# A change to a kernel

A Trainium2 kernel in raw Bass for eight cores. Each change is traced through the code before it is run; then its result is given, and at the end why.

## The inputs

From the reference program:

~~~python
D_MODEL = 1024
BATCH = 32
SEQ = 256
DEPTH = 1
DEC_BATCH = 2
DEC_SEQ = 1024
GRID_W = 64
D_A = 512
N_HEADS_A = 4
HEAD_A = D_A // N_HEADS_A
N_DIRS = 2
D_B = 512
N_POOL_GROUPS = 4
POOL_GROUP = D_B // N_POOL_GROUPS
POOL_WINDOWS = (2, 4, 8, 16)
D_FF = -(-8 * D_MODEL // (3 * 256)) * 256
CHUNK = 32
EPS = 1e-6
SPLITS = [D_A, 2 * D_A, 3 * D_A, 4 * D_A, 5 * D_A, 5 * D_A + D_B, 5 * D_A + D_B + D_MODEL]
IN_COLS = 5 * D_A + D_B + 2 * D_MODEL
def setup_inputs(seed: int = 0) -> dict:
    key = jax.random.key(seed)
    ks = jax.random.split(key, 20)
    nrm = lambda k, shape, scale: jax.random.normal(k, shape, jnp.float32) * scale
    return {
        'x_prompt': nrm(ks[0], (BATCH, SEQ, D_MODEL), 1.0),
        'x_sample': nrm(ks[1], (DEC_BATCH, DEC_SEQ, D_MODEL), 1.0),
        'state_hgrn': nrm(ks[2], (DEC_BATCH, DEPTH, N_DIRS, N_HEADS_A, HEAD_A, HEAD_A), 0.5),
        'c': nrm(ks[3], (DEC_BATCH, D_MODEL), 1.0),
        'c_ctx': nrm(ks[4], (D_MODEL,), 1.0),
        'w_ada': nrm(ks[5], (DEPTH, D_MODEL, 6 * D_MODEL), D_MODEL ** -0.5),
        'b_ada': nrm(ks[6], (DEPTH, 6 * D_MODEL), 0.02),
        'norm1_g': 1.0 + nrm(ks[7], (DEPTH, D_MODEL), 0.05),
        'w_in': nrm(ks[8], (DEPTH, D_MODEL, IN_COLS), D_MODEL ** -0.5),
        'hgrn_lb_logits': nrm(ks[9], (DEPTH + 1, N_DIRS, D_A), 0.5),
        'hgrn_norm_g': 1.0 + nrm(ks[10], (DEPTH, D_A), 0.05),
        'w_branch_a': nrm(ks[11], (DEPTH, D_A, D_MODEL), D_A ** -0.5),
        'pool_w': nrm(ks[12], (DEPTH, N_POOL_GROUPS, POOL_GROUP, POOL_GROUP), POOL_GROUP ** -0.5),
        'pool_scale': 1.0 + nrm(ks[13], (DEPTH, D_B), 0.05),
        'w_branch_b': nrm(ks[14], (DEPTH, D_B, D_MODEL), D_B ** -0.5),
        'w_out': nrm(ks[15], (DEPTH, D_MODEL, D_MODEL), D_MODEL ** -0.5),
        'norm2_g': 1.0 + nrm(ks[16], (DEPTH, D_MODEL), 0.05),
        'w_ffn_in': nrm(ks[17], (DEPTH, D_MODEL, 2 * D_FF), D_MODEL ** -0.5),
        'w_ffn_out': nrm(ks[18], (DEPTH, D_FF, D_MODEL), D_FF ** -0.5),
        'final_g': 1.0 + nrm(ks[19], (D_MODEL,), 0.05),
    }
~~~

## The kernel

This version passes the check below. Parts that the changes do not touch are left out, as marked.

~~~python
import collections
import numpy as np
import ml_dtypes
import concourse.bass as bass
import concourse.mybir as mybir
from concourse.bass_utils import run_bass_kernel_spmd
F32 = mybir.dt.float32
BF16 = mybir.dt.bfloat16
AF = mybir.ActivationFunctionType
ALU = mybir.AluOpType
D = 1024
KC = 8
T = 1280
NT = 10
D_A = 512
D_FF = 2816
FC = 22
IN_COLS = 5120
EPS = 1e-6
CH = 64
NCH = 20
TGS = [(0, 512, 0), (512, 512, 0), (1024, 256, 1)]
N_CORES = 8
SLOT = 4096
def _pool_consts():
    wins = (2, 4, 8, 16)
    p1 = np.zeros((4, 256, 256), np.float32)
    i1 = np.zeros((4, 256), np.float32)
    t = np.arange(256)
    for g, w in enumerate(wins):
        lo = np.clip(t - w // 2, 0, 255)
        hi = np.clip(t + w // 2 - 1, 0, 255)
        for tt in range(256):
            p1[g, tt, lo[tt]:hi[tt] + 1] = 1.0
            cnt = hi[tt] - lo[tt] + 1
            p1[g, tt, tt] -= cnt
            i1[g, tt] = 1.0 / cnt
    p2 = np.zeros((4, 1024, 1024), np.float32)
    i2 = np.zeros((4, 1024), np.float32)
    r = np.arange(16)
    c = np.arange(64)
    for g, w in enumerate(wins):
        rlo, rhi = np.clip(r - w // 2, 0, 15), np.clip(r + w // 2 - 1, 0, 15)
        clo, chi = np.clip(c - w // 2, 0, 63), np.clip(c + w // 2 - 1, 0, 63)
        blk = p2[g].reshape(16, 64, 16, 64)
        for rr in range(16):
            for cc in range(64):
                blk[rr, cc, rlo[rr]:rhi[rr] + 1, clo[cc]:chi[cc] + 1] = 1.0
                cnt = (rhi[rr] - rlo[rr] + 1) * (chi[cc] - clo[cc] + 1)
                blk[rr, cc, rr, cc] -= cnt
                i2[g, rr * 64 + cc] = 1.0 / cnt
    return p1, i1, p2, i2
def _scan_consts():
    s = np.arange(128)[:, None]
    t = np.arange(128)[None, :]
    same = (s // CH) == (t // CH)
    mf = (same & (s <= t)).astype(np.float32)
    mb = (same & (s >= t)).astype(np.float32)
    mf = np.tile(mf, (1, 4))
    mb = np.tile(mb, (1, 4))
    rmask = np.ones((128, 512), np.float32)
    rmask[:, ::CH] = 0.0
    return mf, mb, rmask
def _colT(v, n):
    return np.ascontiguousarray(np.asarray(v, np.float32).reshape(n, 128).T)
def tg_of(i):
    return 0 if i < 4 else (1 if i < 8 else 2)
def plan():
    order = []
    def gate_parts(hh):
        yield [("zog", hh)]
        yield [("proj", hh, 0, 0), ("proj", hh, 0, 1), ("proj", hh, 0, 2)]
        for tg in range(3):
            nxt = tg < 2
            yield [("gA", hh, tg)]
            yield ([("proj", hh, tg + 1, 0)] if nxt else []) + [("gB", hh, tg)]
            yield ([("proj", hh, tg + 1, 1)] if nxt else []) + [("gC", hh, tg)]
            yield ([("proj", hh, tg + 1, 2)] if nxt else []) + [("gD", hh, tg)]
            yield [("gE", hh, tg)]
            yield [("gF", hh, tg)]
        for dr in range(2):
            for part in range(2):
                yield [("tr", hh, dr, part)]
    def scan_parts(hh):
        for step in range(NCH):
            yield [("st", hh, step, 0), ("st", hh, step, 1)]
        for tg in range(3):
            yield [("out", hh, tg)]
    order += [("ada", 0), ("rms", 0, 0), ("ada", 1), ("ada", 2), ("rms", 0, 1), ("ada", 3), ("mod", 0, 0), ("rms", 0, 2),
              ("mod", 0, 1), ("mod", 0, 2)]
    order += [("v", i) for i in range(NT)]
    for part in gate_parts(0):
        order += part
    for hh in range(4):
        a = list(scan_parts(hh))
        b = list(gate_parts(hh + 1)) if hh < 3 else []
        for i in range(max(len(a), len(b))):
            order += a[i] if i < len(a) else []
            order += b[i] if i < len(b) else []
        if hh < 3:
            order.append(("ada", 4 + hh))
    order += [("zp", i) for i in range(NT)]
    order.append(("ada", 7))
    for g in range(4):
        order += [("p1", g, tg) for tg in range(3)] + [("p2", g, tg) for tg in range(3)]
    for n_ in range(8):
        order += [("mrg", n_, tg) for tg in range(3)]
        if n_ < 2:
            order.append(("ada", 8 + n_))
    order += [("wo", n2, tg) for n2 in range(8) for tg in range(3)]
    for tg in range(3):
        order += [("rms", 1, tg), ("mod", 1, tg)]
    for j in range(FC):
        order += [("ff", j, tg) for tg in range(3)]
        if j in (1, 3):
            order.append(("ada", 10 + j // 2))
    order += [("fo", n2, tg) for n2 in range(8) for tg in range(3)]
    for tg in range(3):
        order += [("rms", 2, tg), ("fin", tg)]
    return order
PSUM_OF = {"ada": 1, "rms": 1, "v": 1, "zp": 1, "zog": 3, "proj": 1, "tr": 1, "st": 1, "out": 4, "p1": 1,
           "p2": 1, "mrg": 4, "wo": 1, "ff": 2, "fo": 1}
POOL_OF = {"st": "st", "zog": "g", "proj": "g", "tr": "o", "out": "o"}
BANKS = {"st": (0, 1), "g": (2, 3, 4, 5), "o": (6, 7), "all": tuple(range(8))}
def psum_plan(order):
    turn = {"st": 0, "g": 0, "o": 0, "all": 0}
    full, held, tiles = 0, {}, {}
    for it in order:
        for sub in range(PSUM_OF.get(it[0], 0)):
            pool = POOL_OF.get(it[0], "all")
            b = BANKS[pool][turn[pool] % len(BANKS[pool])]
            turn[pool] += 1
            full += 1
            tiles[(it, sub)] = (b, full, held.get(b))
            held[b] = (it, sub)
    return tiles
def rank_of(order):
    seen, rank = collections.Counter(), {}
    for it in order:
        seen[it[0]] += 1
        rank[it] = seen[it[0]]
    return rank
ORDER = plan()
TILES = psum_plan(ORDER)
N = rank_of(ORDER)
FIRSTS = [(hh, step, dr) for hh in range(4) for step in range(0, NCH, 4) for dr in range(2)]
def build_nc():
    from contextlib import ExitStack
    nc = bass.Bass("TRN2", target_bir_lowering=False)
    def din(name, shape, dt=F32):
        return nc.dram_tensor(name, list(shape), dt, kind="ExternalInput").ap()
    x_d = din("x", [128, KC, T])
    cT_d = din("cT", [128, 16])
    s0_d = din("s0", [5, 2, 4, 128, 128])
    flags_d = din("flags", [128, 10])
    poolA_d = din("poolA", [4, 1024, 1024], BF16)
    poolB_d = din("poolB", [4, 256, 256], BF16)
    invc_d = din("invc", [4, T])
    mf_d = din("mf", [128, 512], BF16)
    mb_d = din("mb", [128, 512], BF16)
    rmask_d = din("rmask", [128, 512])
    idb_d = din("idb", [128, 128], BF16)
    w_ada_d = din("w_ada", [12, 128, KC * 512])
    b_adaT_d = din("b_adaT", [128, 48])
    n1gT_d = din("n1gT", [128, 8])
    n2gT_d = din("n2gT", [128, 8])
    fgT_d = din("fgT", [128, 8])
    w_v_d = din("w_v", [128, KC * 512])
    w_head_d = din("w_head", [4, 128, 4 * KC * 128])
    w_zp_d = din("w_zp", [128, KC * 512])
    w_mrg_d = din("w_mrg", [8, 128, 2 * KC * 128 + 2 * 512])
    lb0T_d = din("lb0T", [128, 8])
    lb1T_d = din("lb1T", [128, 8])
    hngT_d = din("hngT", [128, 4])
    poolw_d = din("poolw", [4, 128, 128])
    pscT_d = din("pscT", [128, 4])
    wout_d = din("wout", [2, 128, KC * 512])
    wffin_d = din("wffin", [11, 128, 4 * KC * 128])
    wffout_d = din("wffout", [8, 128, FC * 128])
    y_d = nc.dram_tensor("y", [128, KC, T], F32, kind="ExternalOutput").ap()
    st_d = nc.dram_tensor("st", [5, 2, 4, 128, 128], F32, kind="ExternalOutput").ap()
    stack = ExitStack()
    with stack:
        ARENA = 212800
        arena = nc.alloc_sbuf_tensor("arena", [128, ARENA // 4], F32)
        base = nc.lookup_mloc(arena).addr
        off = [0]
        def at(name, shape, dt, where):
            return nc.alloc_sbuf_tensor_at(name, list(shape), dt, offset=base + where)
        def alloc(name, shape, dt):
            nbytes = int(np.prod(shape[1:])) * (4 if dt == F32 else 2)
            where = off[0]
            off[0] += (nbytes + 31) // 32 * 32
            assert off[0] <= ARENA, (name, off[0])
            return at(name, shape, dt, where)
        xT = alloc("xT", [128, KC, T], F32)
        hT = alloc("hT", [128, KC, T], BF16)
        ring = alloc("ring", [128, 2, SLOT], BF16)
        identb = alloc("identb", [128, 128], BF16)
        onesb = alloc("onesb", [128, 128], BF16)
        mfm = alloc("mfm", [128, 512], BF16)
        mbm = alloc("mbm", [128, 512], BF16)
        rmask = alloc("rmask", [128, 512], F32)
# ... lines 204 to 227 left out
        obT = alloc("obT", [128, 4, T], BF16)
        ktokB = at("ktokB", [128, 2, 2, NT, 128], BF16, o_ob)
        R0 = off[0]
        qk = alloc("qk", [128, 2, 4, T], BF16)
        vtok = alloc("vtok", [128, NT, 512], BF16)
        zogs = alloc("zogs", [128, 2, T], BF16)
        ktok = alloc("ktok", [128, 2, 2, NT, 128], BF16)
        sbf = alloc("sbf", [128, 2, NCH, 128], BF16)
        csc = alloc("csc", [128, 2, 2, NCH], F32)
        ctmp = alloc("ctmp", [128, 8], F32)
        Xb = alloc("Xb", [128, 2, 2, 128], F32)
        carry = alloc("carry", [128, 2, 128], F32)
        s0t = alloc("s0t", [128, 2, 2, 128], F32)
        sct = alloc("sct", [128, 2, 512], BF16)
        off[0] = max(off[0], R0 + FC * T * 2)
        q32 = alloc("q32", [128, 2, 512], F32)
        LFt = alloc("LFt", [128, 2, 2, 520], F32)
        KKt = alloc("KKt", [128, 2, 2, 512], BF16)
        SGt = alloc("SGt", [128, 2, 2, 512], F32)
        BBt = alloc("BBt", [128, 2, 512], F32)
        pstr = at("pstr", [128, 2, 8 * 1024 + 2 * 256], BF16, R0)
        zpool = at("zpool", [128, NT, 512], BF16, R0 + 34816)
        invb = at("invb", [128, 3, 512], F32, R0 + 45056)
        pmT = at("pmT", [128, 3, 512], BF16, R0 + 51200)
        mergedT = at("mergedT", [128, KC, T], BF16, R0)
        sg32 = at("sg32", [128, 2, 512], F32, R0 + 20480)
        m1 = at("m1", [128, 2, 512], F32, R0 + 24576)
        actT = at("actT", [128, FC, T], BF16, R0)
        banks = [nc.alloc_psum_tensor("ps%d" % i, [128, 512], F32) for i in range(8)]
        def sem(name):
            return stack.enter_context(nc.semaphore(name))
        d_small, d_x = sem("d_small"), [sem("d_x%d" % i) for i in range(3)]
        d_w = [sem("d_w0"), sem("d_w1")]
        d_pa, d_pb = [sem("d_pa0"), sem("d_pa1")], [sem("d_pb0"), sem("d_pb1")]
        d_inv = [sem("d_inv%d" % i) for i in range(3)]
        d_s0 = [[sem("d_s0_%d%d" % (a, b)) for b in range(2)] for a in range(2)]
        d_st, d_y = [sem("d_st0"), sem("d_st1")], sem("d_y")
        t_full, t_sq = sem("t_full"), sem("t_sq")
        a_lb, a_sc, a_sq, a_rs, a_h, a_v, a_zp = [
            sem("a_" + s) for s in ("lb", "sc", "sq", "rs", "h", "v", "zp")]
        a_zog, a_q, a_sg, a_lf, a_cs, a_es, a_el, a_kt = [
            sem("a_" + s) for s in ("zog", "q", "sg", "lf", "cs", "es", "el", "kt")]
        a_osq, a_ors, a_ob, a_gate, a_ff = [sem("a_" + s) for s in ("osq", "ors", "ob", "gate", "ff")]
        v_set, v_lbd, v_om, v_mod, v_G, v_nt, v_v, v_zp = [
            sem("v_" + s) for s in ("set", "lbd", "om", "mod", "G", "nt", "v", "zp")]
        v_bb, v_ct, v_qq, v_kt, v_cz, v_in, v_S, v_car = [
            sem("v_" + s) for s in ("bb", "ct", "qq", "kt", "cz", "in", "S", "car")]
        v_sc, v_on, v_oa, v_pm, v_m, v_mg, v_act, v_res, v_fin = [
            sem("v_" + s) for s in ("sc", "on", "oa", "pm", "m", "mg", "act", "res", "fin")]
        p_z, p_sq, p_kk, p_kd, p_sb = [sem("p_" + s) for s in ("z", "sq", "kk", "kd", "sb")]
        ORDER_OF = {k: [it for it in ORDER if it[0] == k] for k in ("rms", "out")}
        def full(it, sub):
            return TILES[(it, sub)][1]
        def ps_of(it, sub):
            return banks[TILES[(it, sub)][0]]
        def sb_before(hh, step, dr, back):
            q = NCH * hh + step - back
            return N[("st", q // NCH, q % NCH, dr)]
        def freed(it, sub):
            kind, n = it[0], N[it]
            if kind in ("v", "zp"):
                a, v = (a_v, v_v) if kind == "v" else (a_zp, v_zp)
                return (v if it[1] % 2 == 0 else a), it[1] // 2 + 1
            if kind == "proj":
                u = 3 * it[1] + it[2]
                return (a_q, u + 1) if it[3] == 0 else (a_sg, 2 * u + it[3])
            if kind == "tr":
                return (a_kt if it[2] == 0 else v_kt), 2 * (2 * it[1] + it[3] + 1)
            return {
                "ada": ((v_mod, n),), "rms": ((a_rs, 2 * n - 1),),
                "zog": tuple((a_zog, 3 * n - 2 + s) for s in range(3)), "st": ((v_S, n),),
                "out": ((v_sc, 2 * n - 1), (v_sc, 2 * n), (v_on, n), (a_ors, 2 * n - 1)),
                "p1": ((v_pm, n),), "p2": ((a_ob, n),),
                "mrg": ((a_gate, 2 * n - 1), (a_gate, 2 * n), (v_m, 2 * n - 1), (v_m, 2 * n)),
                "wo": ((v_res, n),), "fo": ((v_res, 24 + n),), "ff": ((a_ff, n), (v_act, n)),
            }[kind][sub]
        block = stack.enter_context(nc.Block())
        wblocks, wb_of = [], {}
        def add_block(key, src):
            wb_of[key] = len(wblocks)
            wblocks.append(src)
        for b in range(4):
            add_block(("ada", b), w_ada_d[b])
        add_block("v", w_v_d)
        for h_ in range(4):
            add_block(("h", h_), w_head_d[h_])
            if h_ >= 1:
                add_block(("ada", 3 + h_), w_ada_d[3 + h_])
        add_block("zp", w_zp_d)
        add_block(("ada", 7), w_ada_d[7])
        for n_ in range(8):
            add_block(("m", n_), w_mrg_d[n_])
            if n_ < 2:
                add_block(("ada", 8 + n_), w_ada_d[8 + n_])
        for b in range(2):
            add_block(("o", b), wout_d[b])
        for b in range(11):
            add_block(("f", b), wffin_d[b])
            if b < 2:
                add_block(("ada", 10 + b), w_ada_d[10 + b])
        for b in range(8):
            add_block(("fo", b), wffout_d[b])
        WKEY = {"ada": lambda it: ("ada", it[1]), "v": lambda it: "v", "zp": lambda it: "zp",
                "zog": lambda it: ("h", it[1]), "proj": lambda it: ("h", it[1]), "mrg": lambda it: ("m", it[1]),
                "wo": lambda it: ("o", it[1] // 4), "ff": lambda it: ("f", it[1] // 2), "fo": lambda it: ("fo", it[1])}
        begins, through = {}, {}
        for it in ORDER:
            if it[0] in WKEY:
                k = wb_of[WKEY[it[0]](it)]
                begins.setdefault(k, it)
                through[k] = full(it, PSUM_OF[it[0]] - 1)
        BEGINS = {it: k for k, it in begins.items()}
        def wtile(k, o, shp):
            n_el = int(np.prod(shp))
            return ring[:, k % 2, o:o + n_el].rearrange("p (a b) -> p a b", a=shp[0])
        small = [(cT, cT_d), (identb, idb_d), (badaT, b_adaT_d), (g1c, n1gT_d), (mfm, mf_d), (mbm, mb_d), (rmask, rmask_d),
                 (g2c, n2gT_d), (fgc, fgT_d), (lb0, lb0T_d), (lb1, lb1T_d), (hng, hngT_d), (psc, pscT_d),
                 (flg, flags_d)]
        N_SMALL = 16 * (len(small) + 1)
        def unit(hh, tg):
            return 3 * hh + tg
        def chunk_of(step, dr):
            return step if dr == 0 else NCH - 1 - step
        def kt_of(hh):
            return ktok if hh % 2 == 0 else ktokB
        def st_rank(hh, step, dr):
            return N[("st", hh, step, dr)]
        @block.tensor
        def _(pe):
            def bank_for(it, sub):
                b, _, before = TILES[(it, sub)]
                if before is not None:
                    s, v = freed(*before)
                    pe.wait_ge(s, v)
                return banks[b]
            def feat(pt, w, tg):
                t0, n, g = TGS[tg]
                for kc in range(KC):
                    ins = pe.matmul(pt[:, 0:n], w[:, kc, :], hT[:, kc, t0:t0 + n], start=kc == 0, stop=kc == KC - 1)
                ins.then_inc(t_full, 1)
            for it in ORDER:
                kind = it[0]
                if it in BEGINS:
                    pe.wait_ge(d_w[BEGINS[it] % 2], 16 * (BEGINS[it] // 2 + 1))
                k = wb_of[WKEY[kind](it)] if kind in WKEY else None
                if kind == "ada":
                    wv = wtile(k, 0, (KC, 512))
                    pt = bank_for(it, 0)
                    pe.wait_ge(a_sc, 1)
                    for j in range(4):
                        for kc in range(KC):
                            ins = pe.matmul(pt[:, 2 * j:2 * j + 2], wv[:, kc, j * 128:(j + 1) * 128], scT[:, :, kc],
                                            start=kc == 0, stop=kc == KC - 1)
                    ins.then_inc(t_full, 1)
                elif kind == "rms":
                    _, layer, tg = it
                    t0, n, g = TGS[tg]
                    pt = bank_for(it, 0)
                    pe.wait_ge(v_set, 1)
                    for hf in range(2):
                        if layer == 0:
                            pe.wait_ge(a_sq, 2 * N[it] - 1 + hf)
                        else:
                            pe.wait_ge(p_sq, 2 * (N[it] - 3) - 1 + hf)
                        for j in range(4):
                            ins = pe.matmul(pt[:, 0:n], onesb[:], sqb[:, j, 0:n], start=hf == 0 and j == 0,
                                            stop=hf == 1 and j == 3)
                        if hf == 0:
                            ins.then_inc(t_sq, 1)
                        else:
                            ins.then_inc(t_full, 1)
                elif kind in ("v", "zp"):
                    i = it[1]
                    wv = wtile(k, 0, (KC, 512))
                    pe.wait_ge(a_h, 8 * (tg_of(i) + 1))
                    pt = bank_for(it, 0)
                    for kc in range(KC):
                        ins = pe.matmul(pt[:], hT[:, kc, i * 128:(i + 1) * 128], wv[:, kc, :], start=kc == 0,
                                        stop=kc == KC - 1)
                    ins.then_inc(t_full, 1)
                elif kind == "zog":
                    w = wtile(k, 3 * KC * 128, (KC, 128))
                    for tg in range(3):
                        feat(bank_for(it, tg), w, tg)
                elif kind == "proj":
                    _, hh, tg, which = it
                    feat(bank_for(it, 0), wtile(k, which * KC * 128, (KC, 128)), tg)
                elif kind == "tr":
                    _, hh, dr, part = it
                    tiles = range(8) if part == 0 else range(8, NT)
                    ptb = bank_for(it, 0).bitcast(BF16)
                    pe.wait_ge(v_set, 1)
                    pe.wait_ge(p_kd, 2 * (unit(hh, 1 + part) + 1))
                    for i in tiles:
                        o = (i - 8 * part) * 128
                        ins = pe.transpose(ptb[:, o:o + 128], qk[:, hh % 2, 2 * dr + 1, i * 128:(i + 1) * 128],
                                           identb[:])
                    ins.then_inc(t_full, 1)
                elif kind == "st":
                    _, hh, step, dr = it
# ... lines 428 to 435 left out
                elif kind == "out":
# ... lines 437 to 450 left out
                    for ii in range(ntile):
# ... lines 452 to 456 left out
                        for dr in range(2):
                            for hf in range(2):
                                j = 2 * i + hf
                                c2 = slice(ii * 128 + hf * 64, ii * 128 + (hf + 1) * 64)
                                ins = pe.matmul(po[:, c2], sbf[:, dr, j, :], qk[:, qsl, 2 * dr, j * 64:(j + 1) * 64],
                                                start=False, stop=dr == 1 and hf == 1)
                    ins.then_inc(t_full, 1)
                    pt = bank_for(it, 3)
# ... lines 465 to 488 left out
                elif kind == "mrg":
                    _, n_, tg = it
                    t0, n, g = TGS[tg]
                    feat(bank_for(it, 0), wtile(k, 0, (KC, 128)), tg)
# ... lines 493 to 527 left out
        def _(act):
# ... lines 529 to 532 left out
            for it in ORDER:
                kind = it[0]
                if kind == "rms":
# ... lines 536 to 547 left out
                    act.wait_ge(t_full, full(it, 0))
                    if layer == 0 and tg == 2:
                        act.wait_ge(v_nt, 8)
                    if layer > 0 and tg == 2:
                        act.wait_ge(v_nt if layer == 1 else v_fin, 32 if layer == 1 else 8)
                    act.activation(rstd[:, rs, 0:n], ps_of(it, 0)[:, 0:n], AF.Ln, bias=EPS,
# ... lines 554 to 645 left out
                elif kind == "out":
# ... lines 647 to 656 left out
                    act.activation(rstd[:, 0, 0:n], rstd[:, 0, 0:n], AF.Exp, bias=0.0, scale=-0.5).then_inc(a_ors, 1)
                elif kind == "p2" and it[2] == 2:
                    g = it[1]
                    for tg in range(3):
# ... lines 661 to 682 left out
        def _(dve):
# ... lines 684 to 692 left out
            for it in ORDER:
                kind = it[0]
                if kind == "ada":
                    bb = it[1]
                    dve.wait_ge(t_full, full(it, 0))
# ... lines 698 to 773 left out
                elif kind == "st":
# ... lines 775 to 791 left out
                    else:
                        dve.wait_ge(v_S, st_rank(hh, step - 1, dr))
                    if dr == 0 and first:
                        cj = 1.0
                    elif dr == 0:
# ... lines 797 to 799 left out
                    dve.wait_ge(a_cs, 6 * (hh + 1))
                    if hh + step > 0:
                        dve.wait_ge(p_sb, sb_before(hh, step, dr, 1))
                    dve.wait_ge(t_full, full(it, 0))
                    dve.scalar_tensor_tensor(Xb[:, dr, 1 - a_, :], Xb[:, dr, a_, :], cj, ps_of(it, 0)[:, 0:128],
                                             ALU.mult, ALU.add).then_inc(v_S, 1)
                    if last:
                        dve.wait_ge(v_S, N[it])
                        if m >= 1:
                            dve.wait_ge(d_st[dr], 16 * m)
                        if dr == 0:
                            dve.tensor_scalar(carry[:, dr, :], Xb[:, dr, 1 - a_, :], csc[:, qsl, 0, j:j + 1], None,
                                              ALU.mult, ALU.bypass).then_inc(v_car, 1)
                        else:
                            dve.tensor_copy(carry[:, dr, :], Xb[:, dr, 1 - a_, :]).then_inc(v_car, 1)
                elif kind == "out":
                    _, hh, tg = it
                    t0, n, g = TGS[tg]
                    for dr in range(2):
                        if N[it] > 1:
                            dve.wait_ge(t_full, full(ORDER_OF["out"][N[it] - 2], 2))
                        dve.wait_ge(t_full, full(it, dr))
                        dve.tensor_tensor(sct[:, dr, 0:n], ps_of(it, dr)[:, 0:n], (mfm if dr == 0 else mbm)[:, 0:n],
                                          ALU.mult).then_inc(v_sc, 1)
                    dve.wait_ge(a_ors, 2 * N[it])
                    if N[it] > 1:
                        dve.wait_ge(v_oa, N[it] - 1)
                    dve.tensor_tensor(ntmp[:, 0, 0:n], ps_of(it, 2)[:, 0:n], rstd[:, 0, 0:n],
                                      ALU.mult).then_inc(v_on, 1)
                    dve.wait_ge(v_on, N[it])
                    dve.wait_ge(a_zog, 3 * hh + tg + 1)
                    dve.scalar_tensor_tensor(oaT[:, hh, t0:t0 + n], ntmp[:, 0, 0:n], hng[:, hh:hh + 1],
                                             zogs[:, hh % 2, t0:t0 + n], ALU.mult, ALU.mult).then_inc(v_oa, 1)
                elif kind == "p1" and it[2] == 2:
                    g = it[1]
                    for tg in range(3):
                        n = TGS[tg][1]
                        dve.wait_ge(d_inv[tg], 16 * (g + 1))
                        dve.wait_ge(t_full, full(("p1", g, tg), 0))
                        if g >= 1:
                            dve.wait_ge(t_full, full(("p2", g - 1, tg), 0))
                        dve.tensor_tensor(pmT[:, tg, 0:n], ps_of(("p1", g, tg), 0)[:, 0:n], invb[:, tg, 0:n],
                                          ALU.mult).then_inc(v_pm, 1)
                elif kind == "mrg":
                    _, n_, tg = it
                    t0, n, g = TGS[tg]
                    for br in range(2):
                        dve.wait_ge(a_gate, 2 * N[it] - 1 + br)
                        dve.wait_ge(t_full, full(it, 2 + br))
                        if N[it] > 1:
                            dve.wait_ge(v_mg, N[it] - 1)
                        dve.tensor_tensor(m1[:, br, 0:n], ps_of(it, 2 + br)[:, 0:n], sg32[:, br, 0:n],
                                          ALU.mult).then_inc(v_m, 1)
                    dve.wait_ge(v_m, 2 * N[it])
                    dve.tensor_tensor(mergedT[:, n_, t0:t0 + n], m1[:, 0, 0:n], m1[:, 1, 0:n], ALU.add).then_inc(v_mg, 1)
                elif kind in ("wo", "fo"):
                    _, n2, tg = it
                    t0, n, g = TGS[tg]
                    c0 = 16 if kind == "wo" else 40
                    dve.wait_ge(v_mod, 6 if kind == "wo" else 12)
                    dve.wait_ge(t_full, full(it, 0))
                    dve.scalar_tensor_tensor(xT[:, n2, t0:t0 + n], ps_of(it, 0)[:, 0:n], modT[:, c0 + n2, g:g + 1],
                                             xT[:, n2, t0:t0 + n], ALU.mult, ALU.add).then_inc(v_res, 1)
                elif kind == "ff":
                    _, j, tg = it
                    t0, n, g = TGS[tg]
                    dve.wait_ge(a_ff, N[it])
                    dve.wait_ge(t_full, full(it, 1))
                    dve.tensor_tensor(actT[:, j, t0:t0 + n], ps_of(it, 1)[:, 0:n], ntmp[:, N[it] % 2, 0:n],
                                      ALU.mult).then_inc(v_act, 1)
                elif kind == "fin":
                    tg = it[1]
                    t0, n, g = TGS[tg]
                    dve.wait_ge(a_rs, 2 * (6 + tg + 1))
                    dve.wait_ge(v_res, 24 + N[("fo", 7, tg)])
                    for kc in range(KC):
                        dve.scalar_tensor_tensor(xT[:, kc, t0:t0 + n], xT[:, kc, t0:t0 + n], fgc[:, kc:kc + 1],
                                                 rstd[:, tg % 2, 0:n], ALU.mult, ALU.mult).then_inc(v_fin, 1)
        @block.gpsimd
        def _(pool):
            def load_block(k):
                if k >= 2:
                    pool.wait_ge(t_full, through[k - 2])
                pool.dma_start(out=ring[:, k % 2, 0:wblocks[k].shape[1]], in_=wblocks[k]).then_inc(d_w[k % 2], 16)
            pool.memset(ktok[:].rearrange("p a b c d -> p (a b c d)"), 0.0).then_inc(p_z, 1)
            pool.memset(ktokB[:].rearrange("p a b c d -> p (a b c d)"), 0.0).then_inc(p_z, 1)
            load_block(0)
            for it in ORDER:
                kind = it[0]
                if it in BEGINS and BEGINS[it] + 1 < len(wblocks):
                    load_block(BEGINS[it] + 1)
                if kind == "rms" and it[1] > 0:
                    _, layer, tg = it
                    t0, n, g = TGS[tg]
                    pool.wait_ge(v_res, N[("wo", 7, tg)] if layer == 1 else 24 + N[("fo", 7, tg)])
                    for hf in range(2):
                        if hf == 1:
                            pool.wait_ge(t_sq, N[it])
                        elif layer == 1 and tg == 0:
                            pool.wait_ge(t_full, full(("out", 3, 2), 3))
                        else:
                            pool.wait_ge(t_full, full(ORDER_OF["rms"][N[it] - 2], 0))
                        xs = xT[:, hf * 4:hf * 4 + 4, t0:t0 + n]
                        pool.tensor_tensor(sqb[:, :, 0:n], xs, xs, ALU.mult).then_inc(p_sq, 1)
                elif kind == "gB":
                    _, hh, tg = it
                    n, u = TGS[tg][1], unit(hh, tg)
                    pool.wait_ge(v_om, 2)
                    if u >= 2:
                        pool.wait_ge(p_kd, 2 * (u - 1))
                    for dr in range(2):
                        li = dr * 4 + hh
                        pool.wait_ge(a_sg, 2 * u + dr + 1)
                        pool.tensor_scalar(KKt[:, u % 2, dr, 0:n], SGt[:, u % 2, dr, 0:n], nomlb[:, li:li + 1],
                                           omlb[:, li:li + 1], ALU.mult, ALU.add).then_inc(p_kk, 1)
                elif kind == "gF":
                    _, hh, tg = it
                    t0, n, g = TGS[tg]
                    u = unit(hh, tg)
                    pool.wait_ge(p_kk, 2 * u + 2)
                    if hh >= 2:
                        pool.wait_ge(t_full, full(("out", hh - 2, 2), 2))
                    for dr in range(2):
                        pool.wait_ge(a_el, 2 * u + dr + 1)
                        pool.tensor_tensor(qk[:, hh % 2, 2 * dr + 1, t0:t0 + n], KKt[:, u % 2, dr, 0:n],
                                           LFt[:, u % 2, dr, 8:8 + n], ALU.mult).then_inc(p_kd, 1)
                elif kind == "st":
                    _, hh, step, dr = it
                    j = chunk_of(step, dr)
                    first, m = step % 4 == 0, hh * 5 + step // 4
                    pool.wait_ge(a_cs, 6 * (hh + 1))
                    if first:
                        pool.wait_ge(v_in, 2 * m + dr + 1)
                    else:
                        pool.wait_ge(v_S, st_rank(hh, step - 1, dr))
                    if hh >= 1:
                        pool.wait_ge(t_full, full(("out", hh - 1, 2), 2))
                    if dr == 0 and first:
                        cj = 1.0
                    elif dr == 0:
                        cj = csc[:, hh % 2, 0, j - 1:j]
                    else:
                        cj = csc[:, hh % 2, 1, j:j + 1]
                    pool.tensor_scalar(sbf[:, dr, j, :], Xb[:, dr, step % 2, :], cj, 0.0, ALU.mult,
                                       ALU.add).then_inc(p_sb, 1)
        @block.sync
        def _(sp):
            def x_load(tg):
                t0, n, g = TGS[tg]
                for hf in range(2):
                    sp.dma_start(out=xT[:, 4 * hf:4 * hf + 4, t0:t0 + n],
                                 in_=x_d[:, 4 * hf:4 * hf + 4, t0:t0 + n]).then_inc(d_x[tg], 16)
            x_load(0)
            for tns, src in small:
                sp.dma_start(out=tns[:], in_=src).then_inc(d_small, 16)
            sp.dma_start(out=pw32[:], in_=poolw_d.rearrange("g c d -> c g d")).then_inc(d_small, 16)
            x_load(1)
            x_load(2)
            for it in ORDER:
                kind = it[0]
                if kind == "st":
                    _, hh, step, dr = it
                    m = hh * 5 + step // 4
                    if step % 4 == 0:
                        for q in ((0, 1) if m == 0 else (m + 1,)):
                            if q < 20:
                                if q >= 2:
                                    sp.wait_ge(v_in, 2 * (q - 2) + dr + 1)
                                seg = q % 5 if dr == 0 else 4 - q % 5
                                sp.dma_start(out=s0t[:, dr, q % 2, :],
                                             in_=s0_d[seg, dr, q // 5]).then_inc(d_s0[dr][q % 2], 16)
                    if step % 4 == 3:
                        sp.wait_ge(v_car, 2 * m + dr + 1)
                        sp.dma_start(out=st_d[chunk_of(step, dr) // 4, dr, hh], in_=carry[:, dr, :]).then_inc(d_st[dr], 16)
                elif kind == "p1":
                    _, g, tg = it
                    if tg == 0:
                        if g == 0:
                            sp.wait_ge(t_full, full(("out", 3, 2), 2))
                            sp.wait_ge(v_oa, N[("out", 3, 2)])
                        if g >= 2:
                            sp.wait_ge(t_full, full(("p1", g - 2, 2), 0))
                        pa = pstr[:, g % 2, 0:8192].rearrange("p (a b) -> p a b", a=8)
                        pb = pstr[:, g % 2, 8192:8704].rearrange("p (a b) -> p a b", a=2)
                        sp.dma_start(out=pa, in_=poolA_d[g].rearrange("(st p) t -> p st t", p=128)).then_inc(d_pa[g % 2], 16)
                        sp.dma_start(out=pb, in_=poolB_d[g].rearrange("(st p) t -> p st t", p=128)).then_inc(d_pb[g % 2], 16)
                    if g >= 1:
                        sp.wait_ge(v_pm, 3 * (g - 1) + tg + 1)
                    t0, n, _ = TGS[tg]
                    sp.dma_start(out=invb[:, tg:tg + 1, 0:n],
                                 in_=invc_d[g:g + 1, t0:t0 + n].partition_broadcast(128)).then_inc(d_inv[tg], 16)
                elif kind == "fin":
                    tg = it[1]
                    t0, n, g = TGS[tg]
                    for q in range(4):
                        sp.wait_ge(v_fin, 8 * tg + 2 * q + 2)
                        sp.dma_start(out=y_d[:, 2 * q:2 * q + 2, t0:t0 + n],
                                     in_=xT[:, 2 * q:2 * q + 2, t0:t0 + n]).then_inc(d_y, 16)
            sp.wait_ge(d_y, 16 * 12)
            sp.wait_ge(d_st[0], 16 * 20)
            sp.wait_ge(d_st[1], 16 * 20)
    return nc
_CACHE = {}
def kernel(x_prompt, x_sample, state_hgrn, c, c_ctx, w_ada, b_ada, norm1_g, w_in, hgrn_lb_logits, hgrn_norm_g,
           w_branch_a, pool_w, pool_scale, w_branch_b, w_out, norm2_g, w_ffn_in, w_ffn_out, final_g):
    f32 = lambda a: np.ascontiguousarray(np.asarray(a, dtype=np.float32))
    x_prompt, x_sample, state_hgrn, c, c_ctx = map(f32, (x_prompt, x_sample, state_hgrn, c, c_ctx))
    if "nc" not in _CACHE:
        _CACHE["nc"] = build_nc()
        _CACHE["pc"] = _pool_consts()
        _CACHE["sc"] = _scan_consts()
    nc = _CACHE["nc"]
    p1, i1, p2, i2 = _CACHE["pc"]
    mf, mb, rmask = _CACHE["sc"]
    bf = ml_dtypes.bfloat16
    p1T = np.ascontiguousarray(p1.transpose(0, 2, 1))
    p2T = np.ascontiguousarray(p2.transpose(0, 2, 1))
    poolA_prompt = np.zeros((4, 1024, 1024), np.float32)
    for q in range(4):
        poolA_prompt[:, q * 256:(q + 1) * 256, q * 256:(q + 1) * 256] = p1T
    poolA_prompt = poolA_prompt.astype(bf)
    poolA_sample = p2T.astype(bf)
    poolB = p1T.astype(bf)
    inv_prompt = np.concatenate([np.tile(i1, (1, 4)), i1], axis=1)
    inv_sample = np.concatenate([i2, i1], axis=1)
    lbl = f32(hgrn_lb_logits)
    def kmajor(w):
        w = f32(w)
        return w.reshape(-1, 128, w.shape[1]).transpose(1, 0, 2)
    def tiled(w, width):
        k = kmajor(w)
        return k.reshape(128, k.shape[1], -1, width).transpose(2, 0, 1, 3)
    def flat(a):
        return np.ascontiguousarray(a.reshape(a.shape[:a.ndim - 2] + (-1,)))
# ... lines 1034 to 1052 left out
    for core in range(N_CORES):
# ... lines 1054 to 1064 left out
        else:
# ... lines 1066 to 1071 left out
            pa, inv = poolA_prompt, inv_prompt
        plan.append(segs)
        cT = np.ascontiguousarray(cv.reshape(2, 8, 128).transpose(2, 0, 1).reshape(128, 16))
        m = dict(shared)
        m.update({"x": np.ascontiguousarray(x.T.reshape(KC, 128, T).transpose(1, 0, 2)), "cT": cT, "s0": s0, "flags": flags, "poolA": pa,
                  "invc": np.ascontiguousarray(inv.astype(np.float32))})
        in_maps.append(m)
    res = run_bass_kernel_spmd(nc, in_maps, core_ids=list(range(N_CORES)))
    y_prompt = np.zeros((32, 256, D), np.float32)
# ... lines 1081 to 1094 left out
~~~

## The check

Each version is built for the chip and then run in the instruction-level simulator with its race detector on. The run must end, and the outputs must be finite and agree with the reference within bounds. A version can fail by a data race, a semaphore race, a deadlock, NaN or inf, wrong values, a read of memory that it has not written, or a refusal by the build. The simulator fills memory that was never written with NaN and refuses most reads of bytes that still belong to an earlier tile.

## Change 1, to the kernel above

~~~diff
--- before.py
+++ after.py
@@ -97,23 +97,19 @@
         for i in range(max(len(a), len(b))):
             order += a[i] if i < len(a) else []
             order += b[i] if i < len(b) else []
-        if hh < 3:
-            order.append(("ada", 4 + hh))
+            if i == 6:
+                order.append(("ada", 4 + 2 * hh))
+        order.append(("ada", 5 + 2 * hh))
     order += [("zp", i) for i in range(NT)]
-    order.append(("ada", 7))
     for g in range(4):
         order += [("p1", g, tg) for tg in range(3)] + [("p2", g, tg) for tg in range(3)]
     for n_ in range(8):
         order += [("mrg", n_, tg) for tg in range(3)]
-        if n_ < 2:
-            order.append(("ada", 8 + n_))
     order += [("wo", n2, tg) for n2 in range(8) for tg in range(3)]
     for tg in range(3):
         order += [("rms", 1, tg), ("mod", 1, tg)]
     for j in range(FC):
         order += [("ff", j, tg) for tg in range(3)]
-        if j in (1, 3):
-            order.append(("ada", 10 + j // 2))
     order += [("fo", n2, tg) for n2 in range(8) for tg in range(3)]
     for tg in range(3):
         order += [("rms", 2, tg), ("fin", tg)]
@@ -312,19 +308,17 @@
         for h_ in range(4):
             add_block(("h", h_), w_head_d[h_])
             if h_ >= 1:
-                add_block(("ada", 3 + h_), w_ada_d[3 + h_])
+                add_block(("ada", 2 + 2 * h_), w_ada_d[2 + 2 * h_])
+                add_block(("ada", 3 + 2 * h_), w_ada_d[3 + 2 * h_])
+        for b in range(10, 12):
+            add_block(("ada", b), w_ada_d[b])
         add_block("zp", w_zp_d)
-        add_block(("ada", 7), w_ada_d[7])
         for n_ in range(8):
             add_block(("m", n_), w_mrg_d[n_])
-            if n_ < 2:
-                add_block(("ada", 8 + n_), w_ada_d[8 + n_])
         for b in range(2):
             add_block(("o", b), wout_d[b])
         for b in range(11):
             add_block(("f", b), wffin_d[b])
-            if b < 2:
-                add_block(("ada", 10 + b), w_ada_d[10 + b])
         for b in range(8):
             add_block(("fo", b), wffout_d[b])
         WKEY = {"ada": lambda it: ("ada", it[1]), "v": lambda it: "v", "zp": lambda it: "zp",
~~~

### Trace

1. The hunks, in order.
 - `plan()`, scan loop: the trailing `("ada", 4 + hh)` goes. `("ada", 4 + 2 * hh)` is inserted after interleave index i == 6, and `("ada", 5 + 2 * hh)` follows each scan, hh = 0..3.
 - `plan()`, later: ada 7, ada 8/9 (among `mrg`) and ada 10/11 (among `ff`) are removed.
 - Weight-block list: after `("h", h_)` for h_ = 1..3 come ada 2+2h_ and 3+2h_. Then ada 10 and 11 precede `zp`, and the later ada blocks go.
 - Touched: `ring` slots and `d_w`, `t_full` ranks, PSUM bank turns of pool "all", and the places of the `v_mod` increments in ORDER. No shape or allocation changes.

2. Does the block list still match first-use order? New indices: ada0..3 = 0..3, v = 4, h0 = 5, h1 = 6, ada4 = 7, ada5 = 8, h2 = 9, ada6 = 10, ada7 = 11, h3 = 12, ada8..11 = 13..16, zp = 17. In ORDER, zog 1 (block 6) comes at hh=0, i=0; ada4 at i=6; ada5 after the scan; zog 2 (block 9) at hh=1, i=0. For hh=2: h3, ada8, ada9. For hh=3: ada10, ada11, then zp. First uses rise by one each, so `load_block(BEGINS[it] + 1)` fetches the right successor.

3. Each ada still runs once: pairs (4,5), (6,7), (8,9), (10,11). The rank of ada b is still b+1, so `v_mod` waits of 6 (`wo`) and 12 (`fo`) keep their meaning and are met earlier. These waits close.

4. Where does ada4 fall relative to head 1's weights? `gate_parts(1)` yields: index 0 zog; 1 three proj of tg 0; 2 gA; 3 proj(1,1,0)+gB; 4 proj(1,1,1)+gC; 5 proj(1,1,2)+gD; 6 gE; 7 gF; 8 gA; 9 proj(1,2,0)+gB; 10 proj(1,2,1)+gC; 11 proj(1,2,2)+gD. Each index is preceded by `st` step i, both directions. So ada4 stands between proj(1,1,2) and proj(1,2,0): block 6 (h1) is not finished when block 7 begins. Previously no block began before its predecessor's last use here.

5. Is h1 overwritten in slot 0? Block 8 (ada5) also takes slot 8 % 2 = 0. `load_block(8)` first runs `pool.wait_ge(t_full, through[k - 2])`, that is, through[6]. `through[k] = full(...)` is overwritten at each use in ORDER, so through[6] is the rank of proj(1,2,2). The data are guarded, and there is no overwrite. The question moves to whether that wait can be met.

6. The rank in numbers. Before hh=0's scan: ada 4 + rms 3 + v 10 = 17, zog 3, proj 9, tr 4, total 33. i=0: st 2 + zog 3 → 38. i=1: 2+3 → 43. i=2: 45. i=3: 48. i=4: 51. i=5: 54. i=6: 56. ada4: 57. i=7: 59. i=8: 61. i=9: 64. i=10: 67. i=11: st 69, proj(1,2,2) 70. So at ada4 the Pool stream stops at `t_full >= 70`.

7. What has Pool issued by then? The load is made at the head of the loop body for item ada4, after `st` of steps 0..6 and before `st` step 7. Each `st` does one `then_inc(p_sb, 1)`, so p_sb can reach at most 14. Nothing later on Pool's stream issues while the sequencer sits in the wait.

8. How far does PE get? ada4 itself: `d_w[1] >= 16*(7//2+1) = 64` is met by loads of blocks 1, 3, 5, 7; block 7 was requested at zog 1 and waits only for through[5], proj(0,2,2). Its bank: "all" turn 17 gives bank 1, last held by st(0,6,1), freed by v_S 14. That st on DVE needs p_sb of step 5, which is available. So ada4 can run, giving t_full 57.
 st(0,7,0) and st(0,7,1) use banks 0 and 1. Bank 0 waits v_S 13, and bank 1 waits v_mod 5. Neither is barred by Pool.

9. How far does DVE get? For `st`: `dve.wait_ge(p_sb, sb_before(hh, step, dr, 1))`. Step 7 asks for ranks 13 and 14, which are present, so v_S reaches 16. Step 8, dr 0, asks for N[("st",0,7,0)] = 15. Pool's step 7 `st` is behind the blocked load, so p_sb stays at 14 and DVE stops. v_S stays at 16.

10. Can PE still reach 70? The st(0,8,*) banks wait v_S 15 and 16, which are met, so t_full can come to 61. st(0,9,0) takes bank 0, whose holder is st(0,8,0); `freed` gives `(v_S, 17)`. DVE cannot produce 17. PE's stream is in order, and proj(1,2,0), proj(1,2,1) and proj(1,2,2) all stand after st(0,9,0). t_full halts at 61 or lower.

11. Cycle: Pool waits t_full 70 (PE); PE waits v_S 17 (DVE); DVE waits p_sb 15 (Pool). All three waits are in printed code, apart from PE's `st` body. That body is partly left out, so its `bank_for` call is not visible. Does the cycle depend on it? If PE's `st` ran without a bank wait, bank 0 would be overwritten before DVE reads it; `freed` lists `"st": ((v_S, n),)` for exactly this use. A second place to look is the gate chain.

12. The gate chain, briefly. gB for (1,1) sits at i=9 on Pool, also behind the load, so `p_kk` for that unit would not come, and gF(1,0) at i=7 is held too. proj(1,2,*) need their PSUM banks freed by ACT, whose lines are partly left out, so this is not needed for the finding. Unseen extra waits on PE or DVE could only stop them sooner, since none can raise p_sb.

13. Correction check on another engine: could some other stream raise p_sb or t_full? `p_sb` is raised only in Pool's `st` branch, and `t_full` increments are PE's. SP and ACT offer no way out.

14. Remaining places: ada6 (hh=1) and ada8 (hh=2) have the same pattern and would block likewise; ada10 at hh=3 waits through[14], ada9, which is already done. The trailing odd adas come after all projections and close.

15. Weighing: no data fault precedes the stop, since the slot guard holds. The cycle occurs on every schedule during head 0's scan, around steps 7 to 9. Forecast: the run should hang, with Pool in the ring-slot wait for proj(1,2,2), DVE at `st` step 8 and PE at `st` step 9.

Verdict before the run: it deadlocks (chance of passing: 3 in 100).

### Result

The version deadlocked.

~~~text
DeadlockException: Deadlock detected!
simulate(): machine quiescent with 5 timeline(s) still parked — deadlock:
  Core 0: DVE waits for PL, PL waits for PE, PE waits for DVE.
  Core 0: DVE is stuck at I-6729 (EventSemaphore, just before kernel.py:798): p_sb (Sem171) is 14 and must be >= 15. PL I-8816 (TensorScalarPtr, kernel.py:937) would add 1, but comes 4 instructions after I-8812, where PL is stuck; 145 more instructions would add to it.
  Core 0: PL is stuck at I-8812 (EventSemaphore, just before kernel.py:877): t_full (Sem120) is 61 and must be >= 70. PE I-705 (Matmult, kernel.py:427) would add 1, but comes 3 instructions after I-702, where PE is stuck; 551 more instructions would add to it.
  Core 0: PE is stuck at I-702 (EventSemaphore, just before kernel.py:427): v_S (Sem156) is 16 and must be >= 17. DVE I-6731 (TensorScalarPtr, kernel.py:798) would add 1, but comes 2 instructions after I-6729, where DVE is stuck; 143 more instructions would add to it.
  Core 0: SP is stuck at I-9620 (EventSemaphore, just before kernel.py:967): v_car (Sem157) is 4 and must be >= 5. DVE I-6773 (TensorScalarPtr, kernel.py:805) would add 1, but comes 44 instructions after I-6729, where DVE is stuck; 35 more instructions would add to it.
  Core 0: ACT is stuck at I-5678 (EventSemaphore, just before kernel.py:608): v_bb (Sem150) is 8 and must be >= 9. DVE I-6763 (TensorScalarPtr, kernel.py:729) would add 1, but comes 34 instructions after I-6729, where DVE is stuck; 15 more instructions would add to it.
~~~

## Trying a fix

Step 11 found this cycle: PL at t_full 61 of 70, which is through[6], PE at v_S 16 of 17, DVE at p_sb 14 of 15. `if i == 6:` set it off; one moved line also cures step 14's ada6 and ada8. The SP and ACT lines of the message are consequences.

~~~diff
--- before.py
+++ after.py
@@ -98,5 +98,5 @@
             order += a[i] if i < len(a) else []
             order += b[i] if i < len(b) else []
-            if i == 6:
+            if i == 19:
                 order.append(("ada", 4 + 2 * hh))
         order.append(("ada", 5 + 2 * hh))
~~~

At index 19 the last proj of the next head, index 11, precedes ada 4, 6 and 8, so Pool's slot wait counts only earlier items. Index 19 also follows gF of tg 2, so banks 3 and 5, last held by proj tiles, likely have their ACT releases earlier in ORDER; index 11 could have left those pending. Block order and v_mod ranks stay. The left-out ada branch, which may derive v_G earlier than before, is the main risk. Chance of passing: 86 in 100.

The patched version passed the check.

The run confirms that, with the even ada items after index 19, the program ends and agrees with the reference; the patched version was not run on a chip. The patch cures the fault and adds no wait. It gives up the place between the gate items for ada4, ada6 and ada8. It also moves ada10 later in head 3's scan, where no gate items stand and no move was needed. Index 11 was not tried, so the remark on pending ACT releases, a guess at left-out lines, stays open. `load_block(BEGINS[it] + 1)` still makes Pool wait for the last use of the block before, so any later interleaving of uses needs the same check.

## Why change 1 failed

The rule comes from `load_block(BEGINS[it] + 1)` together with `through[k - 2]`: a block's first use makes Pool wait for the last use of the block before it. That is safe where this last use needs nothing that Pool issues later. Before the change each block began only after its predecessor's last use, so the wait counted earlier items.

These are ordinary semaphore waits in each engine's in-order stream, so a chip would hang too (not run).

The trace in hindsight. Steps 5 to 10 decided it, and their counts match the message. Step 10's "61 or lower" is settled at 61. Step 11 rested on PE's `st` body, which is left out; the message shows that PE does wait for `freed` there. Step 12 left the gate chain open; ACT and SP were also parked, both waiting on DVE increments behind its stop. Step 14 named the same pattern at ada6 and ada8; the failing run stopped before them, and the patched version moves them with the same line and passes.

To carry over. When a work item is moved between the uses of another weight block in a two-slot ring, check what the prefetch at its start waits for, and whether that engine's later items are needed to reach that count.
